# A change to a kernel

A Trainium2 kernel in Tile. Each change is traced through the code before it is run; then its result is given, and at the end why.

## The inputs

From the reference program:

~~~python
D_MODEL = 2048
BATCH = 1
SEQ = 256
DEPTH = 1
S5_WIDTH = D_MODEL // 2
S5_GROUP = 16
S5_GROUPS = S5_WIDTH // S5_GROUP
S5_STATE = 64
S5_DT_MIN = 0.001
S5_DT_MAX = 0.1
DN_HEADS = 8
DN_DK = 128
DN_DV = 128
DN_QK_WIDTH = DN_HEADS * DN_DK
DN_V_WIDTH = DN_HEADS * DN_DV
DN_CONV = 4
DN_CHUNK = 64
DN_DT_MIN = 0.001
DN_DT_MAX = 0.1
FFN_DIM = 5632
FFN_CONV = 3
NORM_EPS = 1e-6
OFF_U = S5_WIDTH
OFF_QKV = OFF_U + 2 * DN_QK_WIDTH + DN_V_WIDTH
OFF_Z = OFF_QKV + DN_V_WIDTH
OFF_BETA = OFF_Z + DN_HEADS
OFF_ALPHA = OFF_BETA + DN_HEADS
OFF_GS = OFF_ALPHA + D_MODEL
N_IN = OFF_GS + D_MODEL
SPLITS = [OFF_U, OFF_QKV, OFF_Z, OFF_BETA, OFF_ALPHA, OFF_GS]
GRID_W = 64
CTX_LEN = 256
D_MIX = D_MODEL
D_ATTN = D_MIX // 2
D_RWKV = D_MIX - D_ATTN
HEAD_DIM = 64
N_HEADS_A = D_ATTN // HEAD_DIM
N_KV_HEADS = 4
GQA_GROUP = N_HEADS_A // N_KV_HEADS
WINDOW = 128
BLOCK = 128
BAND = BLOCK + 2 * WINDOW
ROPE_BASE = 10000.0
RWKV_HEAD = 64
N_HEADS_R = D_RWKV // RWKV_HEAD
def setup_inputs(seed=0):
    out = dict(first_inputs(seed))
    for name, value in second_inputs(seed + 1).items():
        if name != "x":
            out[name + "_2"] = value
    return out
def setup_inputs(seed=0):
    import zlib
    import numpy as np
    out = dict(_drawn_inputs(seed))
    spreads = {}
    factors = {'mix_norm_w': 4.271,
     's5_log_dt': 38.352,
     's5_a_re': 64.0,
     's5_a_im': 38.128,
     's5_b_re': 52.584,
     's5_b_im': 54.912,
     's5_c_re': 53.32,
     's5_c_im': 53.736,
     'dn_norm_w': 8.0,
     'ffn_norm_w': 3.855,
     'final_norm_w': 2.742,
     'ada_b_2': 2.781,
     'norm1_g_2': 5.249,
     'norm2_g_2': 26.113,
     'attn_sink_2': 8.0,
     'w_up_2': 13.557,
     'k_k_2': 200.0,
     'k_a_2': 5.173,
     'lnx_g_2': 172.43,
     'lnx_b_2': 200.0,
     'w0_2': 3.664}
    for name, (base, spread) in spreads.items():
        noise = np.random.default_rng([zlib.crc32(name.encode()), seed]).standard_normal(out[name].shape)
        drawn = base * np.exp(spread * noise) if base else spread * noise
        out[name] = jnp.asarray(drawn.astype(out[name].dtype))
    for name, factor in factors.items():
        out[name] = (out[name] * factor).astype(out[name].dtype)
    return out
~~~

## The kernel

This version passes the check below. Parts that the changes do not touch are left out, as marked.

~~~python
import itertools
from contextlib import ExitStack
import numpy as np
import concourse.bass as bass
import concourse.tile as tile
from concourse import mybir
from concourse._compat import with_exitstack
F32 = mybir.dt.float32
F32R = mybir.dt.float32r
BF16 = mybir.dt.bfloat16
AF = mybir.ActivationFunctionType
ALU = mybir.AluOpType
AX = mybir.AxisListType
PSUM = bass.MemoryType.PSUM
# ... lines 15 to 42 left out
def _constants():
# ... lines 44 to 63 left out
    return np.concatenate([c[n].astype(np.float32) for n, _ in _CS], axis=1)
class Feat:
    def __init__(self, tiles):
        self.tiles = tiles
# ... lines 68 to 71 left out
class Kern:
# ... lines 73 to 83 left out
    def feat(self, n, name, dt=F32):
        return Feat([self.t4([128, 4, 256], dt, name=f"{name}{i}") for i in range(n // 4)])
# ... lines 86 to 91 left out
    def t4(self, shape, dt=F32, name="t4"):
        return self.pb.tile(shape, dt, tag="b4", name=name, bufs=self.N4)
# ... lines 94 to 103 left out
    def pm(self, shape, name="pm"):
        return self.ps.tile(shape, F32, tag="m", name=name, bufs=4)
# ... lines 106 to 115 left out
    def setup(self):
# ... lines 117 to 121 left out
        one = self.pc.tile([128, 1], F32, name="one")
# ... lines 123 to 125 left out
        for nm, v in (("e6", EPS), ("e12", EPS * EPS), ("e6x128", 128 * EPS), ("lnx", 64e-5), ("hpi", float(np.pi / 2))):
            t = self.pc.tile([128, 1], F32, name="eps_" + nm)
            nc.vector.memset(t, v)
            self.eps[nm] = t
# ... lines 130 to 132 left out
        nc.scalar.activation(th, cc, AF.Tanh, scale=0.5)
# ... lines 134 to 221 left out
        per = 1 if w % 128 else 2
# ... lines 223 to 255 left out
    def sumsq(self, x, scale=None, nk=16):
        nc = self.nc
        ps = self.pm([128, 256], name="ss")
        for kt in range(nk):
            sq = self.t1([128, 256], name="sq")
            if scale is None:
                nc.scalar.activation(sq, x(kt), AF.Square)
            else:
                nc.scalar.activation(sq, x(kt), AF.Square, scale=scale(kt))
# ... lines 265 to 272 left out
    def rsqrt(self, ps, scale, bias, name="rs", out=None):
        nc = self.nc
        s = self.t1([128, 256], name="sqrt")
        nc.scalar.activation(s, ps, AF.Sqrt, scale=scale, bias=bias)
# ... lines 277 to 279 left out
    def h_alloc(self, nm, n=16):
        return self.feat(n, nm + "h", F32R), self.feat(n, nm + "l", F32R)
# ... lines 282 to 291 left out
    def qkv(self):
        nc = self.nc
        self.KQ = [self.t4([128, 2, 2, 256], name=f"KQ{i}") for i in range(4)]
# ... lines 295 to 297 left out
        def evac_at(blk):
            def evac(i, ps):
                j0 = blk * 4 + i * 2
                t = self.te([128, 2, 256], name="conv")
                for j in range(2):
                    jj = j0 + j
                    nc.scalar.activation(t[:, j], ps[:, j], AF.Copy, scale=cw[:, 72 + jj:73 + jj])
# ... lines 305 to 309 left out
                nc.scalar.activation(th, t, AF.Tanh)
# ... lines 311 to 322 left out
    def inv_norms(self, sqs, N, kind, bias, scale=1.0, floor=None, s=None, ps=None):
# ... lines 324 to 326 left out
        rows = slice(0, 32 * min(n, 4))
# ... lines 328 to 339 left out
        else:
            nc.scalar.activation(s[rows], src[rows], AF.Sqrt, scale=scale, bias=bias if bias == 0.0 else bias[rows])
# ... lines 342 to 350 left out
    def l2(self, half):
# ... lines 352 to 359 left out
        def root(s, src):
            nc.scalar.activation(s[:, :256], src[:, :256], AF.Sqrt, bias=self.eps["e6"])
            nc.scalar.activation(s[:, 256:], src[:, 256:], AF.Sqrt, scale=128.0, bias=self.eps["e6x128"])
# ... lines 363 to 367 left out
    def beta_alpha(self):
        nc = self.nc
        slab, used = self.t4([128, 1024], name="dn_small"), [0]
# ... lines 371 to 389 left out
        nc.scalar.activation(th, BA[:, :, 0:8], AF.Tanh, scale=0.5)
# ... lines 391 to 397 left out
        nc.scalar.activation(e, ab, AF.Exp, scale=-1.0)
# ... lines 399 to 430 left out
    def decay(self):
# ... lines 432 to 441 left out
        for i in range(2):
# ... lines 443 to 445 left out
            s8 = slice(i * 8, i * 8 + 8)
# ... lines 447 to 460 left out
        for h in range(2):
# ... lines 462 to 469 left out
            qe = self.t4([128, 4, 256], name="qe")
# ... lines 471 to 475 left out
    def inv(self, N):
# ... lines 477 to 488 left out
        R = self.t1([128, 16, 16], name="invR")
# ... lines 490 to 511 left out
        for X, Z, nm in ((R.rearrange("p s t -> p t s"), L2, "invDT"), (R, tmp, "invD")):
            Z = Z if nm == "invDT" else tmp.rearrange("p (t b s) -> p t b s", t=16, b=2)
            nc.scalar.activation(Z[:, :, 0], X, AF.Copy, scale=b2[:, 0:1])
            v.tensor_scalar(Z[:, :, 1], X, b2[:, 1:2], None, ALU.mult)
            d = self.t2([128, 16, 32], name=nm)
# ... lines 517 to 520 left out
    def merge(self, N, dT, dN, alloc=None):
# ... lines 522 to 524 left out
        q32 = [slice(32 * q, 32 * q + 32) for q in range(4)]
# ... lines 526 to 562 left out
    def deltanet(self):
# ... lines 564 to 569 left out
        for j in range(4):
            ps = self.pm([128, 4, 128], name="dn_sc")
            for c in range(4):
                cs = slice(c * 64, c * 64 + 64)
# ... lines 574 to 577 left out
            sj = slice(j * 4, j * 4 + 4)
# ... lines 579 to 583 left out
        for j in range(4):
            sj = slice(j * 4, j * 4 + 4)
# ... lines 586 to 595 left out
        S = self.tq([128, 8, 128], name="dn_S")
        oT = [self.tq([128, 4, 256], name=f"dn_o{i}") for i in range(2)]
        for c in range(4):
            cs = slice(c * 64, c * 64 + 64)
# ... lines 600 to 613 left out
            po = [self.pm([128, 4, 64], name="dn_po") for _ in range(2)] if c else [None, None]
# ... lines 615 to 620 left out
            for j in range(4):
                for e in range(2):
                    h = slice(64 * e, 64 * e + 64)
# ... lines 624 to 626 left out
            if c < 3:
                for e in range(2):
                    h = slice(64 * e, 64 * e + 64)
# ... lines 630 to 640 left out
            for e in range(2):
                h = slice(64 * e, 64 * e + 64)
# ... lines 643 to 648 left out
    def z_gate(self):
        nc = self.nc
        self.zT = self.feat(8, "dn_z")
        def evac_at(blk):
            def evac(i, ps):
                th = self.te([128, 2, 256], name="zth")
                nc.scalar.activation(th, ps, AF.Tanh, scale=0.5)
# ... lines 656 to 711 left out
        two = ki.bitcast(F32)
# ... lines 713 to 718 left out
    def s5_setup(self):
# ... lines 720 to 744 left out
        nc.scalar.activation(sh, red, AF.Sin, scale=0.5)
        nc.scalar.activation(ab, red, AF.Abs)
        nc.scalar.activation(ch, ab, AF.Sin, scale=-0.5, bias=self.eps["hpi"])
# ... lines 748 to 782 left out
        ph, pl = t("ph"), t("pl")
        v.tensor_scalar(ph, phi, 384.0, None, ALU.add)
        v.tensor_scalar(ph, ph, 384.0, None, ALU.subtract)
        v.tensor_tensor(pl, phi, ph, ALU.subtract)
# ... lines 787 to 790 left out
        for w, mul in ((0, 16.0), (1, 1.0)):
# ... lines 792 to 796 left out
            v.scalar_tensor_tensor(r, io, mul, bt(pl), ALU.mult, ALU.mult)
            v.tensor_tensor(f, f, r, ALU.add)
    def s5(self):
# ... lines 800 to 805 left out
        for i8 in range(8):
# ... lines 807 to 809 left out
            for q0 in (0, 2):
# ... lines 811 to 819 left out
                nc.scalar.activation(ts_, ts_, AF.Sin, scale=PI2)
                nc.scalar.activation(tc_, tc_, AF.Sin, scale=-PI2, bias=self.eps["hpi"])
                rows = [slice(32 * (q0 + e), 32 * (q0 + e) + 32) for e in range(2)]
                pws = [self.pm([128, 2, 256], name="s5_pw") for _ in range(2)]
# ... lines 824 to 855 left out
    def dn_proj(self):
        nc = self.nc
        self.mdn = self.feat(16, "mdn")
        for blk in range(4):
            ths = []
            def ev_g(i, ps):
                th = self.te([128, 2, 256], name="gdth")
                nc.scalar.activation(th, ps, AF.Tanh, scale=0.5)
# ... lines 864 to 870 left out
    def gs_gate(self):
        nc = self.nc
        self.gs = self.feat(16, "gs")
        for blk in range(4):
            def ev(i, ps, blk=blk):
                j = blk * 4 + i * 2
                nc.scalar.activation(self.gs.pair(j), ps, AF.Tanh, scale=0.5)
            self.dense(self.a["w_in"], 16, 5136 + blk * 512, 512, self.hh, self.hl, ev)
    def glu(self):
# ... lines 880 to 882 left out
        for blk in range(4):
            ths = []
            def ev_b(i, ps):
                th = self.te([128, 2, 256], name="glth")
                nc.scalar.activation(th, ps, AF.Tanh, scale=0.5)
                ths.append(th)
            def ev_a(i, ps, blk=blk):
# ... lines 890 to 894 left out
                for k in range(2):
                    nc.scalar.activation(mh(j + k), t[:, k], AF.Copy, scale=0.5)
# ... lines 897 to 925 left out
    def ffn(self, up_blocks, down, acc, acc_last=None, before_last=None):
        nsl = FF // 512
        cur = None
        for s in range(nsl + 1):
            val, nxt = up_blocks(s) if s < nsl else None, None
            if val is not None and (cur is None or s == nsl - 1):
                nxt = tuple(self.t4([128, 4, 256], F32R, name=f"hid{i}") for i in range(2))
# ... lines 933 to 935 left out
            if cur is not None:
                ph, pl = cur
                for blk in range(4):
# ... lines 939 to 944 left out
                    self.dense(down, 4, blk * 512, 512, lambda k: ph[:, k], lambda k: pl[:, k], ev, r0=(s - 1) * 4)
            if val is not None and nxt is None:
                nxt = tuple(self.t4([128, 4, 256], F32R, name=f"hid{i}") for i in range(2))
# ... lines 948 to 951 left out
    def ffn1(self):
# ... lines 953 to 958 left out
        def up(s):
            acts = []
            def conv(i, ps, base):
                t = self.te([128, 2, 256], name="fconv")
                for j in range(2):
                    jj = base + s * 4 + i * 2 + j
                    w = lambda k: cw[:, k * 88 + jj:k * 88 + jj + 1]
                    nc.scalar.activation(t[:, j], ps[:, j], AF.Copy, scale=w(2))
# ... lines 967 to 970 left out
            def ev_a(i, ps):
                t = conv(i, ps, 0)
                h = self.te([128, 2, 256], name="fth")
                nc.scalar.activation(h, t, AF.Tanh)
# ... lines 975 to 982 left out
                                             lambda i, ps: ev_v(i, ps, th, tl))
        def acc(s, j, ps):
            d = self.x1.pair(j)
            v.tensor_tensor(d, d, ps, ALU.add)
        self.ffn(up, self.a["ffn_down"], acc)
    def mid_norms(self):
        nc = self.nc
        v = nc.vector
        x = self.x1
        fw = self.P("final_norm_w")
        ss = self.pm([128, 2, 256], name="ss")
        for kt in range(16):
            sq = self.t1([128, 256], name="sq")
            nc.scalar.activation(sq, x(kt), AF.Square)
            g = kt % 4
            o = ss[32 * g:32 * g + 32]
            nc.tensor.matmul(o[:, 0], lhsT=self.w2e[:, kt:kt + 1].to_broadcast([128, 32]), rhs=sq, start=kt < 4,
                             stop=False)
            nc.tensor.matmul(o[:, 1], lhsT=self.ones[:, 0:32], rhs=sq, start=False, stop=kt >= 12)
        r = []
        for i in range(2):
            part = self.t1([128, 256], name="sspart")
            nc.scalar.copy(part, ss[:, i])
            tot = self.pm([128, 256], name="sstot")
            nc.tensor.matmul(tot, lhsT=self.ones, rhs=part, start=True, stop=True)
            if i == 0:
                r = self.rsqrt(tot, 1.0 / (32 * D), self.eps["e12"])
            else:
                self.s1 = part
                nc.scalar.copy(part, tot)
        hh, hl = self.h_alloc("h")
        self.norm_split(x, lambda kt: self.gfw[:, kt:kt + 1], lambda kt: self.mod[:, 0, kt:kt + 1], r, hh, hl)
        self.hh, self.hl = hh, hl
    def x2_spill(self):
        nc = self.nc
        x = self.x1
        fw = self.P("final_norm_w")
        r = self.rsqrt(self.s1, 1.0 / (32 * D), self.eps["e6"])
        self.x2d = self.pd.tile([D, T], F32, name="x2d")
        xd = self.x2d.rearrange("(k p) t -> p k t", p=128)
        for i, t in enumerate(x.tiles):
            for k in range(4):
                kt = i * 4 + k
                nc.vector.scalar_tensor_tensor(x(kt), x(kt), fw[:, kt:kt + 1], r, ALU.mult, ALU.mult)
            nc.sync.dma_start(xd[:, i * 4:i * 4 + 4], t)
    def mod1(self):
        self.gs1 = self.tiny([128, 2, 16], name="gs1")
        for w in range(2):
            self.nc.vector.scalar_tensor_tensor(self.gs1[:, w], self.mod[:, w, 16:32], 1.0, self.P("norm1_g"), ALU.add,
                                                ALU.mult)
        fw = self.P("final_norm_w")
        self.gfw, self.w2e = self.tiny([128, 16], name="gfw"), self.tiny([128, 16], name="w2e")
        self.nc.vector.tensor_tensor(self.gfw, self.gs1[:, 0], fw, ALU.mult)
        self.nc.vector.tensor_tensor(self.w2e, fw, fw, ALU.mult)
        self.nc.vector.tensor_scalar(self.w2e, self.w2e, EPS, None, ALU.add)
    def ctx_norm(self):
        nc = self.nc
        x = self.feat_load(16, "ctx_in", self.a["ctxT"])
        return self.norm_x(x, lambda kt: self.gs1[:, 1, kt:kt + 1],
                           lambda kt: self.mod[:, 1, kt:kt + 1])
    def rw_setup(self):
        nc = self.nc
        v = nc.vector
        mp, mn = self.P("ts_prev"), self.P("ts_next")
        self.tsc = self.tiny([128, 32], name="ts_c0")[:, :29]
        v.scalar_tensor_tensor(self.tsc, mp, -1.0, mn, ALU.mult, ALU.subtract)
        v.tensor_scalar(self.tsc, self.tsc, 1.0, None, ALU.add)
        self.w0h = self.tiny([128, 16], name="w0h")
        self.a0h = self.tiny([128, 16], name="a0h")
        v.tensor_scalar(self.w0h, self.P("w0"), 0.5, None, ALU.mult)
        v.tensor_scalar(self.a0h, self.P("a0"), 0.5, None, ALU.mult)
        self.ka = self.tiny([128, 2, 8], name="ka")
        v.tensor_scalar(self.ka[:, 0], self.P("k_a"), 0.5, None, ALU.mult)
        v.tensor_scalar(self.ka[:, 1], self.P("k_a"), -0.5, 1.0, ALU.mult, ALU.add)
    def shift(self, dst, ps, j, m=128):
        nc = self.nc
        op, on = PV["ts_prev"][0] + j, PV["ts_next"][0] + j
        nc.scalar.activation(dst, ps, AF.Copy, scale=self.tsc[:m, j:j + 1])
        nc.vector.scalar_tensor_tensor(dst[:, 1:], ps[:, :255], self.pv[:m, op:op + 1], dst[:, 1:], ALU.mult, ALU.add)
        nc.vector.scalar_tensor_tensor(dst[:, :255], ps[:, 1:], self.pv[:m, on:on + 1], dst[:, :255], ALU.mult,
# ... lines 1063 to 1078 stand in the diff
        for ch, c0, j0 in (("k", 2560, 8), ("v", 3584, 16), ("r", 1536, 0)):
            if ch in what:
                if half == 0:
                    R[ch] = Feat([])
                R[ch].tiles.append(self.t4([128, 4, 256], name=f"{nm}{ch}{half}"))
                def ev(i, ps, t=R[ch], j0=j0):
                    for j in range(2):
                        f = half * 4 + i * 2 + j
                        self.shift(t(f), ps[:, j], j0 + f)
                self.dense(self.a["w_in2"], 16, c0 + half * 512, 512, h[0], h[1], ev)
        if "k" in what:
            self.rw_kk(R, half)
    def rw_gate(self, R, h):
        nc = self.nc
        g = self.t2([128, 2, 256], name="rw_g")
        def ev(i, ps):
            m = (128, 32)[i]
            self.shift(g[:m, i], ps[:m, 0], 26 + i, m)
            nc.scalar.activation(g[:m, i], g[:m, i], AF.Tanh, scale=0.5)
            nc.vector.tensor_scalar(g[:m, i], g[:m, i], 0.5, 0.5, ALU.mult, ALU.add)
        self.dense(self.a["w_in2"], 16, 4864, 160, h[0], h[1], ev)
        R["g"] = g
    def rw_kk(self, R, half):
        nc = self.nc
        def sq(j):
            def f():
                t = self.t1([128, 256], name="sq")
                nc.scalar.activation(t, R["k"](j), AF.Square, scale=self.P("k_k", j))
                return t
            return f
        s = self.pb.tile([128, 256], F32, tag="nsq", name="rw_nsq", bufs=2)
        R["kkn"][half] = self.inv_norms([sq(half * 4 + j) for j in range(4)], 256, "64", 0.0, floor=1e-12, s=s)
    def rw_front(self, R, hp, up, na, el, N, al):
        nc = self.nc
        v = nc.vector
        f5 = float(np.exp(-0.5))
        c3 = lambda ap: ap.rearrange("p (c t) -> p c t", c=4)
        d8 = lambda ap: ap.rearrange("p d (c t) -> p (d c) t", c=4)
        hs = (slice(0, 64), slice(64, 128))
        cols = slice(hp % 2 * 128, hp % 2 * 128 + 128)
        k_, lo = R["k"](hp), R["lo"]
        rev = lambda ap, d: ap if d == 0 else ap[:, ::-1]
        pk = self.pm([128, 256], name="rw_pk")
        R["kkn"][hp // 4](hp % 4, pk)
# ... lines 1123 to 1134 stand in the diff
        for d in range(2):
            v.tensor_tensor_scan(cum[:, d], self.C("reset"), th[:, d], 0.0, ALU.mult, ALU.add)
        E = th
        nc.scalar.activation(E, cum, AF.Exp, scale=-f5)
        Ei = cum
        nc.scalar.activation(Ei, cum, AF.Exp, scale=f5)
        v.tensor_copy(el[:, hp % 2], E.rearrange("p d (c t) -> p d c t", c=4)[:, :, :, 63])
        kd = self.t2([128, 2, 256], name="rw_kd")
        v.tensor_scalar(kd, ta, self.ka[:, 0, hp:hp + 1], self.ka[:, 1, hp:hp + 1], ALU.mult, ALU.add)
        v.tensor_scalar(ta, ta, 0.5, 0.5, ALU.mult, ALU.add)
        for d in range(2):
            v.tensor_tensor(kd[:, d], kd[:, d], rev(k_, d), ALU.mult)
            v.tensor_tensor(ta[:, d], ta[:, d], rev(kk, d), ALU.mult)
        BK = al("BK")([128, 8, 2, 64], name="rw_BK")
        for e, h in enumerate(hs):
            v.scalar_tensor_tensor(BK[h, :, e], d8(Ei[h]), -1.0, d8(ta[h]), ALU.mult, ALU.mult)
            v.tensor_tensor(BK[h, :, 1 - e], d8(kd[h]), d8(Ei[h]), ALU.mult)
        bk = lambda d, c: BK[:, d * 4 + c].rearrange("p a t -> p (a t)")
        AR = (al("AR") if na == 2 else self.t2)([128, 2, na, 256], name="rw_AR")
        for d in range(2):
            a3, k3, e3 = c3(AR[:, d, 0]), c3(rev(kk, d)), c3(E[:, d])
            v.tensor_tensor(a3[:, :, 1:], k3[:, :, 1:], e3[:, :, :63], ALU.mult)
            nc.scalar.copy(a3[:, :, 0:1], k3[:, :, 0:1])
            if na == 2:
                v.tensor_tensor(AR[:, d, 1], rev(R["r"](hp), d), E[:, d], ALU.mult)
        bon = None
        if na == 2:
            bon = self.t1([128, 256], name="rw_bon")
            v.tensor_tensor(bon, kd[:, 0], kd[:, 1, ::-1], ALU.add)
            v.scalar_tensor_tensor(bon, bon, self.P("r_k", hp), R["r"](hp), ALU.mult, ALU.mult)
        yield
        M1 = al("M")([128, 2, 2, 4, 64], name="rw_M1") if na == 2 else None
        mask = [self.C("mrwkv")[:, a * 64:a * 64 + 64].unsqueeze(1).to_broadcast([128, 4, 64]) for a in range(na)]
        BKT = al("BKT")([128, 2, 4, 128], name="rw_BKT")
        for d in range(2):
            pss = [self.pm([128, 4, na, 64], name="rw_ps") for _ in range(2)]
            for c in range(4):
                cs = slice(c * 64, c * 64 + 64)
                for e in range(2):
                    nc.tensor.matmul(pss[e][:, c], lhsT=bk(d, c)[hs[e]], rhs=AR[hs[e], d, :, cs], start=True, stop=True)
            for e in range(2):
                for a in range(na):
                    v.tensor_tensor(M1[:, e, d] if a else N[e][:, hp % 2, d], pss[e][:, :, a], mask[a], ALU.mult)
            pt = self.pm([128, 4, 128], name="rw_pt")
            for c in range(4):
                nc.tensor.transpose(pt[:, c], bk(d, c), self.C("ident"))
            nc.scalar.copy(BKT[:, d], pt)
        yield AR, M1, BKT, bon
    def rw_quad(self, R, hq, S, first, out, b4=()):
        nc = self.nc
        v = nc.vector
        h0, h1 = slice(0, 64), slice(64, 128)
        hs = (h0, h1)
        na = 2 if out else 1
        al = lambda n: self.t4 if n in b4 else self.tq
        up = []
        for n in ("w_up", "a_up"):
            t = self.pb.tile([128, 256], F32, tag=n, name=n, bufs=1)
            nc.sync.dma_start(t, self.a[n][:, hq * 256:hq * 256 + 256])
            up.append(t)
        el = self.tiny([128, 2, 2, 4], name="rw_el", bufs=3)
        N = [al("N")([128, 2, 2, 4, 64], name=f"rw_N{e}") for e in range(2)]
        fr = [self.rw_front(R, 2 * hq + i, up, na, el, N, al) for i in range(2)]
        for f in fr:
            next(f)
        yield
        fr = [next(f) for f in fr]
        yield
        ARs, Ms, BKTs, bons = zip(*fr)
        Nu = [n.rearrange("p a d c t -> p (a d c) t") for n in N]
        dT, dN = self.inv(lambda h: Nu[h][hs[h]])
        SAV = [al("SAV")([128, 2, 2, 2, 2, 64], name=f"rw_SAV{i}") for i in range(2)]
        vp = R["v"].pair(2 * hq)
        vr = self.t2([128, 2, 256], name="rw_vr")
        nc.scalar.copy(vr, vp[:, :, ::-1])
        idn = self.C("ident")
        for i in range(2):
            pv = self.pm([128, 2, 2, 2, 64], name="rw_pv")
            for p in range(2):
                for d in range(2):
                    nc.tensor.transpose(pv[:, p, d].rearrange("t e f -> t (e f)"), (vp, vr)[d][:, p, i * 128:i * 128 + 128],
                                        idn)
            for c in range(2):
                for e in range(2):
                    nc.scalar.copy(SAV[i][hs[1 - e], c, :, :, e], pv[hs[c], :, :, e])
        sav = lambda c, p, d, e, r=slice(0, 128): SAV[c // 2][r, c % 2, p, d, e]
# ... lines 1221 to 1226 left out
        for p in range(2):
            p2 = self.pm([128, 2, 4, 64], name="rw_p2")
            for d in range(2):
                for c in range(4):
                    for e in range(2):
                        o = hs[1 - e]
                        nc.tensor.matmul(p2[hs[e], d, c], lhsT=N[e][o, p, d, c], rhs=sav(c, p, d, e, o), start=True,
# ... lines 1234 to 1239 left out
        for c in range(4):
# ... lines 1241 to 1243 left out
            cs = slice(c * 64, c * 64 + 64)
            if zero:
                X = P2[:, :, :, 0]
            else:
                px = self.pm([128, 2, 2, 64], name="rw_px")
                for p, d, e in pde:
                    nc.tensor.matmul(px[hs[e], p, d], lhsT=ARs[p][hs[e], d, 0, cs], rhs=S[hs[e], p, d], start=True,
# ... lines 1251 to 1253 left out
            if out:
                py = self.pm([128, 2, 2, 64], name="rw_py")
                for p, d, e in pde:
                    nc.tensor.matmul(py[hs[e], p, d], lhsT=S[hs[e], p, d], rhs=ARs[p][hs[e], d, 1, cs],
                                     start=p == d == 0, stop=False)
            pa = self.pm([128, 2, 2, 64], name="rw_pa")
            for p, d, e in pde:
                nc.tensor.matmul(pa[hs[e], p, d], lhsT=DT[hs[e], p * 8 + d * 4 + c], rhs=X[hs[e], p, d], start=True,
# ... lines 1262 to 1264 left out
            if not out or c < 3:
                pS = self.pm([128, 2, 2, 64], name="rw_pS")
                for p, d, e in pde:
                    nc.tensor.matmul(pS[hs[e], p, d], lhsT=BKTs[p][:, d, c, e * 64:e * 64 + 64], rhs=sav(c, p, d, e),
# ... lines 1269 to 1275 left out
            if out:
                for p, d, e in pde:
                    nc.tensor.matmul(py[hs[e], p, d], lhsT=sav(c, p, d, e), rhs=Ms[p][:, e, d, c], start=False,
# ... lines 1279 to 1295 left out
    def ctx_path(self):
        h = self.ctx_norm()
        self.Sst = self.t4([128, 8, 2, 64], name="rw_S")
# ... lines 1299 to 1306 left out
    def early(self, qs):
        next(qs[0])
        for q, n in zip(qs, qs[1:] + [None]):
            for _ in range(2):
# ... lines 1311 to 1314 left out
    def run(self, g):
        for _ in g:
            pass
    def pipeline(self, qs):
        for i, q in enumerate(qs):
            for _ in range(4):
# ... lines 1321 to 1323 left out
        for _ in qs[-1]:
# ... lines 1325 to 1337 left out
    def rw_out_gate(self):
        nc = self.nc
        g = self.rwR["g"]
        gu = [self.t4([128, 1024], name=f"g_up{i}") for i in range(2)]
# ... lines 1342 to 1344 left out
        for j in range(0, 8, 2):
            pg = self.pacc(name="rw_pg")
            for i in range(2):
                cols = slice((j + i) * 128, (j + i) * 128 + 128)
                nc.tensor.matmul(pg[:, i], lhsT=gu[0][:, cols], rhs=g[:, 0], start=i == 0, stop=False)
                nc.tensor.matmul(pg[:, i], lhsT=gu[1][:32, cols], rhs=g[:32, 1], start=False, stop=i == 1)
# ... lines 1351 to 1377 left out
    def attn_cols(self):
        nc = self.nc
        v = nc.vector
        rp = self.t4([128, 1024], name="rope")
# ... lines 1382 to 1388 left out
        def rope(dst, ps, scale):
            raw = self.te([128, 2, 256], name="rope_raw")
            nc.scalar.activation(raw, ps, AF.Copy, scale=scale)
# ... lines 1392 to 1410 left out
        self.kd = [self.t4([128, 2, 2, 256], name=f"kd{f}") for f in range(2)]
        self.vt = self.t4([128, 4, 4, 64], name="vt")
# ... lines 1413 to 1415 left out
        for s, (k, vv) in enumerate(((kv[0], kv[1]), (ck, cv))):
            for f in range(2):
                hf = slice(64 * f, 64 * f + 64)
                for o in (slice(0, 64), slice(64, 128)):
# ... lines 1420 to 1425 left out
    def attention(self):
# ... lines 1427 to 1432 left out
        hf = (slice(0, 64), slice(64, 128))
        idn = self.C("ident")
        for kvh in range(4):
            k2 = self.kd[kvh % 2][:, kvh // 2]
            KS = self.t4([128, 2, 2, 256], F32R, name="at_ks")
            self.split(KS[:, 0], KS[:, 1], k2)
            q2 = self.qT.pair(kvh * 2)
            QS = self.t4([128, 2, 2, 256], F32R, name="at_qs")
# ... lines 1441 to 1444 left out
            for qb in range(2):
                pob = self.ps.tile([128, 2, 256], F32, tag="ada", name="at_po", bufs=1)
                po, rb = (pob[:, i].rearrange("p (f t) -> p f t", f=2) for i in range(2))
                qs = slice(qb * 128, qb * 128 + 128)
                i0 = (kvh * 2 + qb) * 4
                m0 = 128 - 128 * qb
                for f in range(2):
                    j = kvh * 2 + f
                    ps = [self.pacc(name="at_ps").rearrange("p a t -> p (a t)") for _ in range(2)]
# ... lines 1454 to 1479 left out
                i4 = slice(i0, i0 + 4)
# ... lines 1481 to 1510 left out
    def ffn2(self):
# ... lines 1512 to 1517 left out
        def up(s):
            acts = []
            def ev_a(i, ps):
                h = self.te([128, 2, 256], name="fth")
                nc.scalar.activation(h, ps, AF.Tanh, scale=0.5)
# ... lines 1523 to 1545 left out
        self.ffn(up, self.a["w2"], acc, acc_last, before_last)
# ... lines 1547 to 1647 left out
def _layout(inputs):
    g = lambda n: np.asarray(inputs[n])
    cols = []
    for n, w in _PV:
        if n in _PV_REPLICATED:
            cols.append(_replicated(g(_PV_REPLICATED[n])))
        elif n == "s5_log_dt":
            cols.append(_feature_major(np.repeat(g(n).reshape(-1), 64), w))
        else:
            cols.append(_feature_major(g(_PV_FROM.get(n, n)), w))
    a = {"pv": np.concatenate(cols, axis=1), "cst": _constants(), "rope": _rope()}
# ... lines 1659 to 1683 left out
~~~

## The check

Each version is built for the chip and then run in the instruction-level simulator with its race detector on. The run must end, and the outputs must be finite and agree with the reference within bounds. A version can fail by a data race, a semaphore race, a deadlock, NaN or inf, wrong values, a read of memory that it has not written, or a refusal by the build. The simulator fills memory that was never written with NaN and refuses most reads of bytes that still belong to an earlier tile. Tile gives a tile its slot at its first write; tiles of one tag take their slots in the order in which the code first writes them, while other ready work may be reordered; a deadlock over slots is found when the kernel is built.

## Change 1, to the kernel above

~~~diff
--- before.py
+++ after.py
@@ -1063,16 +1063,12 @@
                                        ALU.add)
     def rw_lora(self, R, h, nm):
         nc = self.nc
-        lo = self.t4([128, 2, 2, 256], name=nm + "lora")
-        nc.gpsimd.memset(lo[0:64, :, 1], 0.0)
-        nc.gpsimd.memset(lo[64:128, :, 0], 0.0)
+        lo = self.t4([128, 2, 256], name=nm + "lora")
         def ev(i, ps):
             for l in range(2):
                 t = self.t1([128, 256], name="lo_raw")
                 self.shift(t, ps[:, l], 24 + l)
-                for d in range(2):
-                    hd = slice(64 * d, 64 * d + 64)
-                    nc.scalar.activation(lo[hd, l, d], t[hd], AF.Copy if l else AF.Tanh)
+                nc.scalar.activation(lo[:, l], t, AF.Copy if l else AF.Tanh)
         self.dense(self.a["w_in2"], 16, 4608, 256, h[0], h[1], ev)
         R["lo"] = lo
     def rw_cols(self, R, h, what, nm, half):
@@ -1123,12 +1119,13 @@
         kk = self.t1([128, 256], name="rw_kk")
         v.scalar_tensor_tensor(kk, k_, self.P("k_k", hp), pk, ALU.mult, ALU.mult)
         th, ta = self.t2([128, 2, 256], name="rw_th"), self.t2([128, 2, 256], name="rw_ta")
+        pl = [self.pm([128, 2, 256], name="rw_pl") for _ in range(2)]
+        for l in range(2):
+            for d in range(2):
+                nc.tensor.matmul(pl[d][:, l], lhsT=up[l][hs[d], cols], rhs=lo[hs[d], l], start=True, stop=True)
         for x, l, bias in ((th, 0, self.w0h), (ta, 1, self.a0h)):
-            pl = self.pm([128, 2, 256], name="rw_pl")
-            nc.tensor.matmul(pl.rearrange("p d t -> p (d t)"), lhsT=up[l][:, cols],
-                             rhs=lo[:, l].rearrange("p d t -> p (d t)"), start=True, stop=True)
             for d in range(2):
-                nc.scalar.activation(rev(x[:, d], d), pl[:, d], AF.Tanh, scale=0.5,
+                nc.scalar.activation(rev(x[:, d], d), pl[d][:, l], AF.Tanh, scale=0.5,
                                      bias=bias[:, d * 8 + hp:d * 8 + hp + 1])
         v.tensor_scalar(th, th, 0.5, 0.5, ALU.mult, ALU.add)
         cum = self.t2([128, 2, 256], name="rw_cum")
~~~

### Trace

1. The hunks.
- Hunk 1, `rw_lora`: `lo` (tag "b4") shrinks from [128, 2, 2, 256] to [128, 2, 256]. The two `gpsimd.memset` lines go. The two half-partition activations per `l` become one activation over 128 partitions into `lo[:, l]`.
- Hunk 2, `rw_front`: one `pl` tile per `l` (tag "m", `bufs=4`) becomes two tiles, one per `d`, both [128, 2, 256]. One K=128, N=512 matmul per `l` becomes two K=64, N=256 matmuls. The Tanh reads `pl[d][:, l]` in place of `pl[:, d]`.

2. Is every byte of the new `lo` written before it is read? The old tile held zeros in `lo[0:64, :, 1]` and `lo[64:128, :, 0]`, and those came from the memsets. The new tile has no `d` axis. `ev` writes `lo[:, 0]` (Tanh) and `lo[:, 1]` (Copy), each 128 partitions by 256 columns. That covers 2 × 256 × 4 = 2048 bytes per partition, the whole tile. The source `t` is written in full by the first line of `shift`, `nc.scalar.activation(dst, ps, AF.Copy, scale=...)`. The `dense` call has width 256, two column groups of 128, matching `ps[:, l]` for l = 0, 1; the call is unchanged. No zero region remains to be filled.

3. What goes with the memsets? They were the first writes of `lo`, so the "b4" slot was taken at the memset. It is now taken at the first activation inside `ev`, after the matmuls of `dense`. Their dependencies on `lo` were read-after-write edges to the old matmul, and these concerned bytes that no longer exist. Can the later first write close a slot cycle? `lo` holds its slot from a later point and is released after the same last readers, the `rw_front` matmuls. A shorter lifetime does not raise the number of live "b4" tiles. The body of `dense` and `N4` are left out. The tag size stays 4096 bytes, set by tiles such as [128, 4, 256].

4. Do the values agree? Old: `pl[m, d, t]` = sum over k in 0..127 of `up[l][k, cols][m]` × `lo[k, l, d, t]`. For d = 0 only k in 0..63 is non-zero, and holds f(`t[k]`). For d = 1 only k in 64..127 is non-zero. New: `pl[d][m, l, t]` = sum over k in `hs[d]` of `up[l][k, cols][m]` × `lo[k, l, t]`, with `hs = (slice(0, 64), slice(64, 128))` and `lo[k, l]` = f(`t[k]`). The terms are the same, less the products with zero. The index swap in the reader: x = `th`, l = 0 reads `pl[0][:, 0]` and `pl[1][:, 0]`, both made from `up[0]` (`w_up`), with `w0h`. x = `ta`, l = 1 reads `pl[d][:, 1]`, from `up[1]` (`a_up`), with `a0h`. `rev(x[:, d], d)` and the bias index `d * 8 + hp` are untouched. `cols` is 0:128 for hp = 0 and 128:256 for hp = 1 and hp = 7, inside the 256 columns of `up`.

5. Are the matmul operands legal? `lhsT` is [64, 128] fp32 in SBUF, `rhs` is [64, 256] fp32 in SBUF, and both start at partition 64·d. The output is 128 partitions from 0, 256 fp32 columns, 1024 bytes inside one 2 KiB bank. The Trainium skill, "TensorE: Matmul & The Clock Gate", states that the row tile follows the operands' start partition at 0/32/64/96 and the column tile follows the output's start. Rows 0 and 64 with column 0 meet this, and `lhsT` and `rhs` agree on the row.

6. Do two row tiles write one bank? The Trainium skill, "PSUM — Partial Sum Buffer", warns that different row tiles must not reach the same bank at once, and that this raises a collision. Issue order: (l0, d0) rows 0–63 into `pl[0]` columns 0:256; (l0, d1) rows 64–127 into `pl[1]` columns 0:256; (l1, d0) into `pl[0]` columns 256:512; (l1, d1) into `pl[1]` columns 256:512. Each tile is 2048 bytes, one full bank. `pl[0]` receives only row tile 0, `pl[1]` only row tile 64. Both tiles are live together until the Tanh reads, so they sit in different banks. The line `pl[d][:, l]` with `hs[d]` ties the bank to the row tile.

7. The neighbours on TensorE. Before: `R["kkn"][hp // 4](hp % 4, pk)` writes `pk`, a separate "m" tile; its body is left out. If a `pl` tile takes a slot that `pk` or an older tile held, it waits for that tile's release, which follows its reader on another engine (`kk` for `pk`), and that reader followed the matmul's completion. After: the second front's `pk`, then `pss`. Any reuse of a `pl` bank waits on the four ScalarE reads in the same way. A row tile therefore never enters a reused bank while the earlier tile's writer is still in flight.

8. Does the second `start=True` spoil the first result? The l = 1 matmul clears the written-bits over the bank on all four quadrants. The same PSUM page states that only bits are cleared and unwritten bytes keep their data, readable by ScalarE. Each matmul has `start=True, stop=True`, so nothing accumulates afterwards onto columns 0:256. The Tanh for l = 0 reads correct data.

9. TensorE write against ScalarE read in one bank: the read of `pl[0][:, 0]` and the write of `pl[0][:, 1]` touch disjoint columns of one bank. All four matmuls are traced before the first activation, and Tile serializes same-bank pairs of two engines within a tensor. The read of `pl[0][:, 0]` thus follows the (l1, d0) matmul.

10. Slots of tag "m". Per front: `pk`, `pl[0]`, `pl[1]`, three tiles as before, though both `pl` are now needed at once. First writes go `pk`, `pl[0]`, `pl[1]`. `pk` is released after `kk`, which needs no `pl`. The demand is two slots at once out of four. Front 0 takes three tiles; front 1 takes a fourth, then waits for free slots, such as those of `pk` and `pl[0]` of front 0, whose readers depend only on earlier matmuls and on "t2" slots for `th`, `ta`. The `yield` in `rw_front` comes after all reads of `pl`. Could an interleaved quad hold three "m" slots across a yield? The printed loop's `px`, `py`, `pa`, `pS` are traced with their readers in one trip; the yield positions there are left out. The printed `pss` pair plus `pt` has the same two-at-once demand, with `bufs=4` covering it.

11. Weighing. The values match term by term (step 4), `lo` is fully written (step 2), and the slot demand fits. The riskiest new access is the pair of K=64 matmuls from rows 0 and 64 issued back to back. It is closed by `pl = [self.pm(...) for _ in range(2)]` indexed by `d`, one bank per row tile. The remaining doubt lies in unprinted lines around slots. The version is expected to pass.

Verdict before the run: it passes the check (chance of passing: 91 in 100).

### Result

The version passed the check. It also gave the right result on a Trainium2 chip.

## Why change 1 passed

A near version failed with a data race:

~~~text
PsumBankConflict: PSUM bank conflict (core 0): PE WRITE(rw_pl_11523) and the earlier PE WRITE(rw_pl_11523) both use PSUM bank 2, partitions 0-31, and nothing orders them: the earlier instruction is PE instruction #7311 and engine PE is only synchronized with PE instructions through #7308. PSUM collision: two Tensor Engine matmuls from different row tiles (stationary operands at SBUF partitions 0 and 64, tiling mode 64x128) write the same PSUM bank quadrant (partitions 0-127 and 0-127) without ordering. The PE array runs different row tiles of one tiling mode concurrently; on trn2 this is NRT error 1004 (PSUM_COLLISION) at 4 or more fp32 columns per matmul and silently wrong sums at 1-2 colum [cut]
~~~

From that version to this one:

~~~diff
--- before.py
+++ after.py
@@ -1120,10 +1120,11 @@
         v.scalar_tensor_tensor(kk, k_, self.P("k_k", hp), pk, ALU.mult, ALU.mult)
         th, ta = self.t2([128, 2, 256], name="rw_th"), self.t2([128, 2, 256], name="rw_ta")
+        pl = [self.pm([128, 2, 256], name="rw_pl") for _ in range(2)]
+        for l in range(2):
+            for d in range(2):
+                nc.tensor.matmul(pl[d][:, l], lhsT=up[l][hs[d], cols], rhs=lo[hs[d], l], start=True, stop=True)
         for x, l, bias in ((th, 0, self.w0h), (ta, 1, self.a0h)):
-            pl = self.pm([128, 2, 256], name="rw_pl")
             for d in range(2):
-                nc.tensor.matmul(pl[:, d], lhsT=up[l][hs[d], cols], rhs=lo[hs[d], l], start=True, stop=True)
-            for d in range(2):
-                nc.scalar.activation(rev(x[:, d], d), pl[:, d], AF.Tanh, scale=0.5,
+                nc.scalar.activation(rev(x[:, d], d), pl[d][:, l], AF.Tanh, scale=0.5,
                                      bias=bias[:, d * 8 + hp:d * 8 + hp + 1])
         v.tensor_scalar(th, th, 0.5, 0.5, ALU.mult, ALU.add)
~~~

The risky place is the split of one K=128 matmul into two K=64 matmuls. `lhsT=up[l][hs[d], cols]` and `rhs=lo[hs[d], l]` start at partition 0 for d = 0 and partition 64 for d = 1, two different row tiles, and both write all 128 output partitions. The deciding rule comes from the Trainium skill, "PSUM — Partial Sum Buffer": different row tiles must not use one bank at the same time, and software has to keep them apart. The message agrees.

The passing version allocates `pl = [self.pm([128, 2, 256], name="rw_pl") for _ in range(2)]` and writes `pl[d][:, l]`. Each tile is 2 × 256 × 4 = 2048 bytes per partition, one bank, and both are live together, so each row tile has a bank of its own.

The near version took one `pl` per `l` and wrote `pl[:, d]` from both row tiles back to back. The message names that pair: two PE writes of `rw_pl_11523` in bank 2, stationary operands at partitions 0 and 64, unordered. Disjoint columns do not help, and 256 columns exceed the 4 at which the message gives error 1004. The near version on a chip: not run. The old `pl` was also indexed by `d`, but one full-row matmul wrote it.

The trace in hindsight. Step 6 decided it: `pl[d][:, l]` ties each bank to one row tile, the line the near version lacked. Steps 7 and 10 each slip in a detail, and neither touches the cause. Step 7 has the reuse of a `pl` bank wait on four ScalarE reads, but each `pl[d]` has two readers, l = 0 and l = 1; four is the total over both tiles. Step 10 says the readers of `pk` and `pl[0]` need only earlier matmuls and slots for `th` and `ta`, but the reader of `pk` writes `kk` and so also needs a slot from `self.t1`.

Some steps rested on left-out lines: steps 2 and 3 on the body of `dense` and on `N4`, step 7 on the body behind `R["kkn"]`, and step 10 on the yield positions in `rw_quad`. Step 3's argument that a shorter lifetime cannot close a slot cycle was not proved from printed lines. The successful build settles both slot doubts, "b4" and "m". The right result on the chip supports steps 4 and 8.

To carry over. When a matmul is split by slicing its operands at different start partitions, and the parts write the same quadrants with nothing ordering them, check that the index choosing the row slice also chooses the PSUM tile. Different columns of one bank do not keep row tiles apart when they write the same quadrants.
